# A change to a kernel

A Trainium2 kernel in raw Bass. Each change is traced through the code before it is run; then its result is given, and at the end why.

## The inputs

From the reference program:

~~~python
D_MODEL = 1024
BATCH = 1
SEQ = 256
DEPTH = 1
RET_WIDTH = D_MODEL
RET_HEADS = 8
RET_HEAD_DIM = RET_WIDTH // RET_HEADS
RET_CHUNK = 128
ROPE_BASE = 10000.0
LRU_WIDTH = D_MODEL
LRU_BLOCKS = 8
LRU_BLOCK_DIM = LRU_WIDTH // LRU_BLOCKS
LRU_C = 8.0
CONV_WIDTH = 4
MIX_WIDTH = RET_WIDTH + LRU_WIDTH
IN_SPLITS = (RET_WIDTH, 2 * RET_WIDTH, 3 * RET_WIDTH, 4 * RET_WIDTH, 4 * RET_WIDTH + LRU_WIDTH)
IN_WIDTH = 4 * RET_WIDTH + 2 * LRU_WIDTH
NORM_EPS = 1e-6
D_MIX = D_MODEL
HEAD_DIM = 64
ATTN_WIDTH = D_MIX // 2
CONV_WIDTH_2 = D_MIX // 4
POOL_WIDTH = D_MIX - ATTN_WIDTH - CONV_WIDTH_2
N_ATTN_HEADS = ATTN_WIDTH // HEAD_DIM
POOL_WINDOWS = (2, 4, 8, 16)
N_POOL_GROUPS = len(POOL_WINDOWS)
POOL_GROUP = POOL_WIDTH // N_POOL_GROUPS
CONV_K = 3
MOBA_BLOCK = 256
MOBA_TOP_K = 3
NUM_BUCKETS = 32
MAX_DISTANCE = 1024
D_FF = ((8 * D_MODEL // 3 + 255) // 256) * 256
IN_COLS = 3 * ATTN_WIDTH + 3 * CONV_WIDTH_2 + POOL_WIDTH
DEEPNORM_ALPHA = (2.0 * DEPTH) ** 0.25
def setup_inputs(seed=0):
    out = dict(first_inputs(seed))
    for name, value in second_inputs(seed + 1).items():
        if name != "x":
            out[name + "_2"] = value
    for name, value in third_inputs(seed + 2).items():
        if name != "x":
            out[name + "_3"] = value
    return out
def setup_inputs(seed=0):
    import zlib
    import numpy as np
    out = dict(_drawn_inputs(seed))
    spreads = {}
    factors = {'conv_b': 3.721,
     'gate_a_b': 8.0,
     'gate_x_b': 8.0,
     'mem_norm_3': 8.0,
     'ffn1_norm_3': 5.315,
     'xattn_norm_3': 8.0,
     'ffn2_norm_3': 5.523,
     'rwkv_w1_3': 8.0,
     'rwkv_w2_3': 8.0,
     'rwkv_a0_3': 6.872,
     'rwkv_k_k_3': 8.0,
     'rwkv_k_a_3': 5.341,
     'rwkv_ln_w_3': 6.423,
     'rwkv_ln_b_3': 8.0,
     'gmlp_v_norm_3': 33.467,
     'gmlp_b_s_3': 5.336}
    for name, (base, spread) in spreads.items():
        noise = np.random.default_rng([zlib.crc32(name.encode()), seed]).standard_normal(out[name].shape)
        drawn = base * np.exp(spread * noise) if base else spread * noise
        out[name] = __import__('jax').numpy.asarray(drawn.astype(out[name].dtype))
    for name, factor in factors.items():
        out[name] = (out[name] * factor).astype(out[name].dtype)
    return out
~~~

## The kernel

This version passes the check below. Parts that the changes do not touch are left out, as marked.

~~~python
import math
from contextlib import ExitStack
import numpy as np
import concourse.bass as bass
from concourse import mybir
F32 = mybir.dt.float32
ALU = mybir.AluOpType
ACT = mybir.ActivationFunctionType
AX = mybir.AxisListType
P = 128
T = 256
C = 1024
# ... lines 13 to 30 left out
    unit, bank, out = 0, 0, {}
    for name, np_, nd in stages:
        out[name] = (unit, bank)
        unit, bank = unit + np_ + nd, bank + np_
# ... lines 35 to 51 left out
def constants():
# ... lines 53 to 60 left out
    out["mean_h"] = (half / 64.0).astype(f)
    out["centre_h"] = (np.eye(P, dtype=f) - out["mean_h"]).astype(f)
# ... lines 63 to 128 left out
class Ctx:
    def __init__(self, nc, ctx, io):
        self.nc, self.io = nc, io
        self.S = Sems(nc, ctx)
# ... lines 133 to 141 left out
        self.eps = sb("eps", [P, 4])
# ... lines 143 to 157 left out
        self.ps = ctx.enter_context(nc.psum_tensor("ps", [P, 8, 512], F32))
    def p(self, name, j=0, n=1):
        return self.par[:, PCOL[name] + j:PCOL[name] + j + n]
    def c(self, name):
        a, b = CCOL[name]
        return self.con[:, a:b]
# ... lines 164 to 231 left out
def d_unit(c, pe, n, x2, first, last, j=None, before={}):
    c.wait_loaded(pe, n, j)
    w = c.ring[:, n % UNITS, :].rearrange("p (k n) -> p k n", k=2)
    for m in range(KB):
        if m in before:
            before[m]()
        for k in range(2):
            mm = c.nc.tensor.matmul(c.ps[:, 4 + m // 2, (m % 2) * T:(m % 2) * T + T],
                                    w[:, k, m * P:m * P + P], x2(k),
                                    start=first and k == 0 and m % 2 == 0, stop=last and k == 1,
# ... lines 242 to 255 left out
def try_root(c, act, n):
    c.nc.scalar.activation(c.std[:, 0:1], c.eps[:, 0:1], ACT.Sqrt).then_inc(c.S["std_tried"], 1)
# ... lines 258 to 271 left out
def rms_root(c, act, k):
    act.wait_ge(c.S["mean_sq_ready"], k + 1)
    c.nc.scalar.activation(c.std[:, 0:T], c.ps[:, 4, 0:T], ACT.Sqrt, bias=c.eps[:, 0:1])\
        .then_inc(c.S["std_ready"], 1)
def lone_root(c, act, k):
    act.wait_ge(c.S["mean_sq_ready"], k + 1)
    c.nc.scalar.activation(c.small[:, 232:234], c.ps[:, 4, 0:2], ACT.Sqrt, bias=c.eps[:, 0:1])\
# ... lines 279 to 285 left out
    mm = c.nc.tensor.matmul
# ... lines 287 to 294 left out
        ins = mm(c.ps[:, 4, T + n * P:T + n * P + P], c.small[:, 234 + n:235 + n].to_broadcast([P, P]), c.c("ident"),
                 start=True, stop=True)
# ... lines 297 to 300 left out
        mm = c.nc.tensor.matmul(c.ps[:, 4, 0:T], c.c("mean_c"), c.sq[:, b, :], start=b == 0, stop=b == 1)
# ... lines 302 to 409 left out
def prepare_weights(c, pool, name, part=slice(None)):
    S, v = c.S, c.nc.gpsimd
    i = FAST_ORDER.index(name)
    end = FAST_Z[FAST_ORDER[i + 1]] if i + 1 < len(FAST_ORDER) else len(FAST_UNIT)
    for z in range(FAST_Z[name], end)[part]:
# ... lines 415 to 433 left out
def fast_products(c, pe, n, z, pairs, xs, ts, g, first, last, before_t=None, token_major=False,
                  before_last=None, between=None):
    mm = c.nc.tensor.matmul
# ... lines 437 to 443 left out
    for b, group in enumerate((("p1", "p2", "p6", "p3"), ("p5", "p7", "p4"))):
        if b and between:
            between()
        for i, p in enumerate(group):
            if p == "p6" and before_t:
                before_t()
            for j, k in enumerate(pairs):
# ... lines 451 to 453 left out
                ins = mm(fast_bank(c, g, b)[:, i * P:i * P + P], *(sides[::-1] if token_major else sides),
                         start=first and i == 0 and j == 0, stop=last and j == len(pairs) - 1,
# ... lines 456 to 463 left out
    S = c.S
# ... lines 465 to 506 left out
def copy_first(c, act, g):
    act.wait_ge(c.S["fast_bank0"], g + 1)
    c.nc.scalar.activation(first_product(c, g), fast_bank(c, g, 0)[:, 0:P], ACT.Copy).then_inc(c.S["fast_p1"], 1)
def fast_scalar(c, act, name, f):
    S, nc = c.S, c.nc
    _, q0 = PLAN[name]
    g = FAST_G[name]
    def first(g):
        copy_first(c, act, g)
    for i in range(FFI):
        if i == 0:
            c.wait_read(act, q0)
        else:
            first(g)
# ... lines 521 to 525 left out
        if i:
            first(g + 1)
# ... lines 528 to 531 left out
    for b in range(4):
        first(g + b)
# ... lines 534 to 539 left out
    v, S = c.nc.vector, c.S
# ... lines 541 to 565 left out
    S, v = c.S, c.nc.vector
# ... lines 567 to 596 left out
    S, r = c.S, RESID.index(name)
# ... lines 598 to 625 left out
NK = {name: i for i, name in enumerate(NORMS)}
# ... lines 627 to 635 left out
HR = {name: 4 * i + 4 for i, name in enumerate(RESID)}
DPROJ = ["b1_out", "b2_out", "b2_ffn"] + [n for n in RESID[1:] if n not in ("gm_out", "l0_xo", "l1_xo")]
def b1_scalar(c, act):
    S, nc, W = c.S, c.nc, c.work
# ... lines 640 to 647 left out
    def lru_gates(n):
# ... lines 649 to 652 left out
        bank = c.ps[:, 6 + n % 2, :]
        nc.scalar.activation(tmp[:, 0, :], bank[:, 0:T], ACT.Tanh, scale=0.5,
                             bias=c.small[:, 64 + n:65 + n]).then_inc(S["b1_gate_r"], 1)
        nc.scalar.activation(tmp[:, 1, :], bank[:, T:2 * T], ACT.Tanh, scale=0.5,
                             bias=c.small[:, 72 + n:73 + n]).then_inc(S["b1_gate_i"], 1)
        act.wait_ge(S["b1_gate_r"], n + 1)
        for s, (col, f) in enumerate(((80, ACT.Exp), (88, ACT.Tanh), (80, ACT.Tanh), (96, ACT.Exp))):
            nc.scalar.activation(tmp[:, 2 + s, :], tmp[:, 0, :], f, scale=c.small[:, col + n:col + n + 1],
                                 bias=c.small[:, col + n:col + n + 1]).then_inc(S["b1_gate_ready"], 1)
    n0, q0 = PLAN["b1_q"]
    for u in range(8):
# ... lines 664 to 666 left out
        else:
            copy_first(c, act, u - 2)
# ... lines 669 to 679 left out
    for u in range(4):
        copy_first(c, act, 6 + u)
# ... lines 682 to 698 left out
    nc.scalar.activation(W[7][:, :, :], W[7][:, :, :], ACT.Sqrt).then_inc(S["b1_lru_act"], 1)
    for p in range(5):
        gate(2 * p if p < 4 else 7)
        if p > 0:
            act.wait_ge(S["b1_var"], p)
            nc.scalar.activation(W[9][:, 2 * p - 2:2 * p, :],
                                 c.ps[:, 7, :].rearrange("p (m t) -> p m t", m=2), ACT.Sqrt,
                                 bias=c.eps[:, 0:1]).then_inc(S["b1_var_read"], 1)
# ... lines 707 to 716 left out
    S, nc, W = c.S, c.nc, c.work
# ... lines 718 to 816 left out
def b1_vector(c, dve, ch):
    S, nc, W = c.S, c.nc, c.work
    v = nc.vector
    for i, e in enumerate((EPS, 1e-5, 64e-5)):
        ch.step(v.memset(c.eps[:, i:i + 1], e))
# ... lines 822 to 976 left out
            lru_out(1)
    lru_out(2)
    lru_out(3)
    add_residual(c, dve, "b1_out", PLAN["b1_out"][0] + 7, 1.0)
    rms_vector(c, dve, "b1_out", c.h)
ALPHA = 2.0 ** 0.25
def at(v, step, j):
    return v if j is None else j * step + v
def ln_tensor(c, pe, k):
    S, mm = c.S, c.nc.tensor.matmul
    def mean():
        pe.wait_ge(S["ln_sum"], 6 * k + 3)
        for b in range(2):
            ins = mm(c.ps[:, 4, 0:T], c.c("mean_c"), c.sq[:, b, :], start=b == 0, stop=b == 1)
        ins.then_inc(S["ln_mean"], 1)
    def variance():
        pe.wait_ge(S["ln_sum"], 6 * k + 6)
        for b in range(2):
            ins = mm(c.ps[:, 5, 0:T], c.c("mean_c"), c.sq[:, b, :], start=b == 0, stop=b == 1)
        ins.then_inc(S["ln_var"], 1)
    mem_unit(c, pe, 4 * k, between=mean)
    mem_unit(c, pe, 4 * k + 1, between=variance)
    mem_unit(c, pe, 4 * k + 2)
    mem_unit(c, pe, 4 * k + 3)
LN_SQUARES = (None, 6, 7, 5)
def ln_square(c, b):
    if b == 0:
        return c.sq[:, 0:2, :]
    return c.ps[:, LN_SQUARES[b], :].rearrange("p (m t) -> p m t", m=2)
def ln_rstd(c):
    return c.ps[:, 4, T:2 * T]
def ln_scalar(c, act, k):
    S = c.S
    A = c.nc.scalar.activation
    g = FAST_G[("mem_k", "mem_v")[k]]
    for b in range(4):
        act.wait_ge(S["ln_centred"], 8 * k + 2 * b + 2)
        A(ln_square(c, b), c.h[:, 2 * b:2 * b + 2, :], ACT.Square).then_inc(S["ln_sq"], 1)
    copy_first(c, act, g)
    act.wait_ge(S["ln_var"], k + 1)
    A(c.std[:, 0:T], c.ps[:, 5, 0:T], ACT.Sqrt, bias=c.eps[:, 1:2]).then_inc(S["ln_std"], 1)
    def kept(u):
        if k == 0:
            return
        act.wait_ge(S["fast_read"], g + u + 1)
        A(token_view(c.work[9])[:, :, u * 256:u * 256 + 256].rearrange("p t (i n) -> p i t n", i=2),
          c.hid[:, u % 2, :].rearrange("p (i t n) -> p i t n", i=2, t=2), ACT.Copy).then_inc(S["mem_v_kept"], 1)
    def shifted(b):
        act.wait_ge(S["ln_scaled"], 8 * k + b + 1)
# ... lines 1026 to 1034 stand in the diff
            gains(c, NK["l0_ffn1"], b // 2)
    kept(1)
    for u in (2, 3):
        copy_first(c, act, g + u)
        kept(u)
def ln_vector(c, dve, k, n, gain, ch):
    S, v = c.S, c.nc.vector
    for b in range(4):
        if k == 0:
            wait_bank(c, dve, "b2_out", n, b)
            new = c.ps[:, 4 + b, :]
        else:
            g, new = FAST_G["b2_ffn"] + 2 * FFI + b, c.t1[:, b % 2, :]
            fast_sum(c, dve, g, new, lambda: wait_bank(c, dve, "b2_ffn", n, b), ch)
            dve.wait_ge(S["fast_read"], g + 1)
        v.scalar_tensor_tensor(
            out=c.h[:, 2 * b:2 * b + 2, :], in0=c.h[:, 2 * b:2 * b + 2, :], scalar=ALPHA,
            in1=new.rearrange("p (m t) -> p m t", m=2), op0=ALU.mult, op1=ALU.add)\
            .then_inc(S["ln_x"], 1)
        if b:
            dve.wait_ge(S["ln_x"], 4 * k + b + 1)
            if b > 1:
                dve.wait_ge(S["ln_sum"], 6 * k + b - 1)
            v.tensor_tensor(c.sq[:, 0:2, :], c.h[:, 0:2, :] if b == 1 else c.sq[:, 0:2, :],
                            c.h[:, 2 * b:2 * b + 2, :], ALU.add).then_inc(S["ln_sum"], 1)
    dve.wait_ge(S["ln_mean"], k + 1)
    for b in range(KB):
        v.tensor_tensor(c.h[:, b, :], c.h[:, b, :], c.ps[:, 4, 0:T], ALU.subtract)\
            .then_inc(S["ln_centred"], 1)
    for b in range(1, 4):
        dve.wait_ge(S["ln_sq"], 4 * k + b + 1)
        if b > 1:
            dve.wait_ge(S["ln_sum"], 6 * k + 3 + b - 1)
        v.tensor_tensor(c.sq[:, 0:2, :], c.sq[:, 0:2, :], ln_square(c, b), ALU.add).then_inc(S["ln_sum"], 1)
    name = ("mem_k", "mem_v")[k]
    g0, n0 = FAST_G[name], PLAN[name][0]
    def summed(u):
        out = c.hid[:, u % 2, :] if k else c.work[8][:, 2 * u:2 * u + 2, :].rearrange("p j t -> p (j t)")
        if k and u >= 2:
            dve.wait_ge(S["mem_v_kept"], u - 1)
        fast_sum(c, dve, g0 + u, out, lambda: c.wait_done(dve, n0 + u), ch)
    def scaled(b):
        v.scalar_tensor_tensor(out=c.h[:, b, :], in0=c.h[:, b, :], scalar=c.p(gain, b), in1=ln_rstd(c),
                               op0=ALU.mult, op1=ALU.mult).then_inc(S["ln_scaled"], 1)
    def folded_in(b):
        add_squares(c, dve, NK["l0_ffn1"], b)
    summed(0)
    dve.wait_ge(S["ln_std"], k + 1)
    ch.step(v.reciprocal(ln_rstd(c), c.std[:, 0:T]))
# ... lines 1084 to 1100 left out
    W = c.work
# ... lines 1102 to 1116 left out
    S, nc, V, mm = c.S, c.nc, b2_views(c), c.nc.tensor.matmul
# ... lines 1118 to 1187 left out
        ins = mm(c.ps[:, 5, b * T:b * T + T], c.wpool[:, b, :], V.pooled[:, b, :], start=True, stop=True)
# ... lines 1189 to 1203 left out
    name, S = "mem_k" if u < 4 else "mem_v", c.S
# ... lines 1205 to 1218 left out
def b2_scalar(c, act):
    S, nc, V = c.S, c.nc, b2_views(c)
# ... lines 1221 to 1235 left out
    for s in range(11):
        if s < 8:
            act.wait_ge(S["b2_max"], s + 1)
            lg = V.logit[s % 4]
            nc.scalar.activation(lg[:, 0:P], lg[:, 0:P], ACT.Exp, bias=c.small[:, 2 * s:2 * s + 1],
                                 accum_out=c.small[:, 32 + 2 * s:33 + 2 * s]).then_inc(S["b2_exp"], 1)
            nc.scalar.activation(lg[:, P:384], lg[:, P:384], ACT.Exp, bias=c.small[:, 2 * s + 1:2 * s + 2],
# ... lines 1243 to 1262 left out
def b2_vector(c, dve, ch):
    S, nc, V = c.S, c.nc, b2_views(c)
# ... lines 1265 to 1273 left out
    bias = c.table
# ... lines 1275 to 1302 left out
    for s in range(9):
# ... lines 1304 to 1313 left out
        if s < 8:
# ... lines 1315 to 1318 left out
            v.scalar_tensor_tensor(out=lg, in0=c.ps[:, 4 + s % 2, 0:384], scalar=0.125, in1=bias[:, s, :],
# ... lines 1320 to 1337 left out
        ins = v.tensor_scalar(V.mix[:, 6 + b, :], c.ps[:, 5, b * T:b * T + T], c.p("pool_scale_2", b), None,
                              ALU.mult)
# ... lines 1340 to 1353 left out
def conv_scalar(c, act, V):
    S, nc = c.S, c.nc
    n0, q0 = PLAN["b2_ffn"]
    def tap0(i, g):
# ... lines 1358 to 1360 left out
        for m in range(2):
            nc.scalar.activation(V.cv[2 * g + i % 2][:, m, :], src[:, m * T:m * T + T], ACT.Identity,
                                 scale=conv_column(c, "ffn_conv_w_2", 2, i, g, m),
                                 bias=conv_column(c, "ffn_conv_b_2", 0, i, g, m)).then_inc(S["b2_tap0"], 1)
# ... lines 1365 to 1367 left out
    for i in range(FFI):
        copy_first(c, act, FAST_G["b2_ffn"] + 2 * i)
# ... lines 1370 to 1372 left out
        copy_first(c, act, FAST_G["b2_ffn"] + 2 * i + 1)
# ... lines 1374 to 1378 left out
    for b in range(4):
        copy_first(c, act, FAST_G["b2_ffn"] + 2 * FFI + b)
def conv_vector(c, dve, V, ch):
    S, v = c.S, c.nc.vector
# ... lines 1383 to 1445 left out
    S, nc, W, mm = c.S, c.nc, c.work, c.nc.tensor.matmul
# ... lines 1447 to 1513 left out
def xattn_scalar(c, act, i, r):
    S, nc, W = c.S, c.nc, c.work
# ... lines 1516 to 1521 left out
    copy_first(c, act, g0)
# ... lines 1523 to 1529 left out
    for s in range(7):
        if s == 3:
            probabilities_kept(1)
        if s < 4:
            act.wait_ge(S["x_max"], 4 * i + s + 1)
            for n in range(2):
                nc.scalar.activation(W[2][:, 2 * s + n, :], c.bank(q0 + s)[:, n * T:n * T + T], ACT.Exp,
                                     scale=1.0 / 16, bias=c.small[:, 4 * s + n:4 * s + n + 1],
                                     accum_out=c.small[:, 32 + 4 * s + n:33 + 4 * s + n])\
                    .then_inc(S["x_exp"], 1)
        if s == 1:
            copy_first(c, act, g0 + 1)
# ... lines 1542 to 1550 left out
    for b in range(4):
        copy_first(c, act, g0 + 2 + b)
# ... lines 1553 to 1556 left out
    S, W, v, m = c.S, c.work, c.nc.vector, c.small
# ... lines 1558 to 1609 left out
    S, W, mm = c.S, c.work, c.nc.tensor.matmul
# ... lines 1611 to 1662 left out
def gmlp_scalar(c, act):
    S, nc, W = c.S, c.nc, c.work
# ... lines 1665 to 1674 left out
    for u in range(8):
        copy_first(c, act, g0 + u)
# ... lines 1677 to 1687 left out
    nc.scalar.activation(c.small[:, 4:6], c.small[:, 2:4], ACT.Sqrt).then_inc(S["gm_std"], 1)
    def gelu(u):
        copy_first(c, act, g0 + 8 + u)
# ... lines 1691 to 1709 left out
    for b in range(4):
        copy_first(c, act, g0 + 14 + b)
# ... lines 1712 to 1714 left out
def gmlp_vector(c, dve, ch):
    S, W, v, m = c.S, c.work, c.nc.vector, c.small
# ... lines 1717 to 1741 left out
    for part in range(4):
        for n in range(2):
            sl = (slice(None), slice(2 * part, 2 * part + 2), slice(None))
# ... lines 1745 to 1794 left out
def rw_views(c):
    W = c.work
# ... lines 1797 to 1799 left out
    class V:
# ... lines 1801 to 1809 left out
        low, inv = W[2], W[6]
        invt_parts = (blocks(c.hid[:, :, :].rearrange("p a b -> p (a b)")), blocks(tab[:, 0:1024]))
        zed_parts = tuple(blocks(t[:, :, :].rearrange("p a b -> p (a b)")) for t in (c.th, c.t1))
        gk = gv = x1 = W[1]
        rk, rb, a1, mt, rt = W[0], W[4], c.sq, W[2], W[7]
        state = [t.rearrange("p (b i) -> p b i", b=8) for t in (c.th[:, 0, :], c.th[:, 1, :], c.t1[:, 0, :])]
        pend = c.small[:, 160:192].rearrange("p (b n) -> p b n", b=8)
        neg_ka = c.small[:, 192:200]
    return V
def rw_invt(V, b):
    return V.invt_parts[b // 4][:, b % 4, :]
def rw_zed(V, b):
    return V.zed_parts[b // 4][:, b % 4, :]
def half(e):
    return slice(64 * e, 64 * e + 64)
def slot(n, e):
    return slice(128 * n + 64 * e, 128 * n + 64 * e + 64)
def in_bank(b, n, e):
    return slice(256 * (b % 2) + 128 * n + 64 * e, 256 * (b % 2) + 128 * n + 64 * e + 64)
def chunk(ch):
    return slice(64 * ch, 64 * ch + 64)
def problems(g):
    return [(b, n, e, cc) for b in (2 * g, 2 * g + 1) for n in range(2) for e in range(2) for cc in range(2)]
def rw_flat(x):
    return x.rearrange("p b (s t) -> p (b s) t", t=64)
def rw_split(x):
    return x.rearrange("p b (n r t) -> p r (b n) t", n=2, r=2)
def two_banks(c, first, step, i, width):
    banks = c.ps[:, first:first + step + 1:step, 0:4 * width]
    return banks.rearrange("p r (s x) -> p r s x", x=width)[:, :, :, 64 * i:64 * i + 64]
def solve_step(kind, l, i):
    return 8 * (l - 1) + {"t": (1, 2, 4, 5), "z": (3, 6), "q": (7, 8)}[kind][i]
def mask_step(kind, l, g):
    return 8 * (l - 1) + {"z": 0, "q": 4}[kind] + g + 1
def solve_banks(l):
    return (0, 4) if l % 2 else (4, 0)
def halves(j):
    return [(b, n, e, cc) for b in range(4 * j, 4 * j + 4) for n in range(2) for e in range(2) for cc in range(2)]
def at_slot(b, n):
    return slice(128 * (b % 4) + 64 * n, 128 * (b % 4) + 64 * n + 64)
def bonus_bank(p):
    return 0 if p else 6
def vt_bank(g):
    return (3, 4, 5, 0)[g]
def gv_bank(g):
    return (4, 5, 2, 3)[g]
def post_bank(g):
    return (4, 6, 0, 2)[g]
def solved_bank(c, bank):
# ... lines 1859 to 1864 stand in the diff
    ident = c.c("ident")
    pe.wait_ge(S["h_ready"], HR["l0_ffn1"] - 1)
    lone_tensor(c, pe, NK["l0_mix"])
    n0, q0 = PLAN["rw_r"]
    first_two_units(c, pe, n0, q0, W[1], S["rw_mix"])
    for u in range(2, 4):
        p_unit(c, pe, n0 + u, q0 + u, W[1])
    pe.wait_ge(S["lora_loaded"], 80)
    pe.wait_ge(S["rw_mix"], 48)
    for k in range(KB):
        mm(c.ps[0:64, 4, 0:T], V.lora1[:, k, 0:64], W[4][:, k, :], start=k == 0, stop=k == KB - 1)
        mm(c.ps[64:128, 4, 0:T], V.lora1[:, k, 64:128], W[5][:, k, :], start=k == 0, stop=k == KB - 1)
    for k in range(KB):
        i = k % 4
        mm(c.ps[32 * i:32 * i + 32, 6, 0:T], V.lora1[:, k, 256:288], W[6][:, k, :], start=k < 4, stop=k >= 4)
    for k in range(KB):
        ins = mm(c.ps[:, 5, 0:T], V.lora1[:, k, 128:256], W[6][:, k, :], start=k == 0, stop=k == KB - 1)
    ins.then_inc(S["rw_lora_mm"], 1)
    def gate_tail():
        pe.wait_ge(S["rw_lora_g"], 1)
        mm(c.ps[:, 7, 0:T], c.c("sum_4"), c.sq[:, 4, :], start=True, stop=True).then_inc(S["rw_lora_mm"], 1)
    def low_rank(p):
        if p == 0:
            pe.wait_ge(S["rw_lora_act"], 4)
            pe.wait_ge(S["rw_lora_g"], 3)
        else:
            pe.wait_ge(S["rw_z_read"], 6 * p)
        blocks = [(4 + 2 * i, slice((2 * p + i) * P, (2 * p + i) * P + P)) for i in range(2)]
        for b0, o in blocks:
            mm(c.ps[:, b0, 0:T], V.lora_wa[0:64, o], c.sq[0:64, 0, :], start=True, stop=True)
            mm(c.ps[:, b0 + 1, 0:T], V.lora_wa[64:128, o], c.sq[64:128, 0, :], start=True, stop=True)
        for b0, o in blocks:
            mm(c.ps[:, b0, T:2 * T], V.lora_g[:, o], c.sq[:, 1, :], start=True, stop=False, skip_group_check=True)
        for i, (b0, o) in enumerate(blocks):
            rows = slice(32 * i, 32 * i + 32)
            mm(c.ps[:, b0, T:2 * T], V.lora_gt[rows, o], c.sq[rows, 2, :], start=False, stop=True,
               skip_group_check=True).then_inc(S["rw_z_mm"], 1)
    def head_sums(g):
        pe.wait_ge(S["rw_kk_sq"], g + 1)
        if g == 0:
            pe.wait_ge(S["rw_z_read"], 24)
        for b in (2 * g, 2 * g + 1):
            ins = mm(c.ps[:, 4 + g, (b % 2) * T:(b % 2) * T + T], c.c("sum_h"), V.norm[:, b, :], start=True, stop=True)
        ins.then_inc(S["rw_kk_sum"], 1)
    n0, q0 = PLAN["rw_k"]
    inside, behind = ((), (1,), (3,), ()), ((0,), (2,), (), ())
    for u in range(4):
        p_unit(c, pe, n0 + u, q0 + u, W[2], between=gate_tail if u == 0 else lambda: [low_rank(p) for p in inside[u]])
        for p in behind[u]:
            low_rank(p)
        if u > 1:
            head_sums(2 * u - 4)
            if u == 2:
                head_sums(1)
    n0, q0 = PLAN["rw_v"]
    for u in range(4):
        p_unit(c, pe, n0 + u, q0 + u, W[3])
        if u == 0:
            head_sums(3)
# ... lines 1924 to 1930 stand in the diff
        ins.then_inc(S["rw_rk_sum"], 1)
    pe.wait_ge(S["rw_norm"], 4)
    bonus_sum(0)
    for u in range(4):
        c.wait_read(pe, PLAN["rw_v"][1] + u)
    for g in range(4):
        for b in (2 * g, 2 * g + 1):
            for n in range(2):
                ins = mm(c.ps[:, vt_bank(g), in_bank(b, n, 0).start:in_bank(b, n, 1).stop],
                         W[2][:, b, n * P:n * P + P], c.c("centre_h"), start=True, stop=True)
        ins.then_inc(S["rw_vt_mm"], 1)
    for p in range(4):
        two = (2 * p, 2 * p + 1)
        every = problems(p)
        if p:
            bonus_sum(p)
        pe.wait_ge(S["rw_tilde"], 4 * p + 2)
        for b, n, e, cc in every:
            ch = 2 * n + cc
            ins = mm(c.ps[half(cc), 1 + e, 128 * (b % 2) + 64 * n:128 * (b % 2) + 64 * n + 64],
                     W[0][half(e), b, chunk(ch)], W[4][half(e), b, chunk(ch)], start=True, stop=True)
        ins.then_inc(S["rw_pair"], 1)
        pe.wait_ge(S["rw_tilde"], 4 * p + 3)
        if p == 0:
            pe.wait_ge(S["rw_copied"], 2)
        else:
            pe.wait_ge(S["rw_masked"], p)
            pe.wait_ge(S["rw_mats"], 3 * p - 2)
        for b, n, e, cc in every:
            ch = 2 * n + cc
            out = c.ps[half(cc), 3 + e, 256 * (b % 2) + 128 * n:256 * (b % 2) + 128 * n + 128]
# ... lines 1962 to 1969 stand in the diff
        ins.then_inc(S["rw_pair"], 1)
        pe.wait_ge(S["rw_bonus"], p + 1)
        if p == 0:
            pe.wait_ge(S["rw_copied"], 4)
        for b in two:
            for n in range(2):
                ins = tr(c.ps[:, 0, in_bank(b, n, 0).start:in_bank(b, n, 1).stop], W[0][:, b, n * P:n * P + P], ident)
        ins.then_inc(S["rw_pair"], 1)
        pe.wait_ge(S["rw_tilde"], 4 * p + 4)
        if p:
            pe.wait_ge(S["rw_mats"], 3 * p)
        for b, n, e, cc in every:
            ch = 2 * n + cc
            out = c.ps[half(cc), 6 + e, 256 * (b % 2) + 128 * n:256 * (b % 2) + 128 * n + 128]
            ins = mm(out.rearrange("p (a t) -> p a t", a=2), W[1][half(e), b, chunk(ch)],
                     c.big[half(e), 0:8:7, b, chunk(ch)], start=True, stop=True)
        ins.then_inc(S["rw_pair"], 1)
        pe.wait_ge(S["rw_copied"], 4 + 4 * p + 2)
        for b in two:
            for n in range(2):
                ins = tr(c.ps[:, 5, in_bank(b, n, 0).start:in_bank(b, n, 1).stop], W[1][:, b, n * P:n * P + P], ident)
        ins.then_inc(S["rw_pair"], 1)
    for g in range(4):
        if g == 0:
            pe.wait_ge(S["rw_mats"], 10)
        elif g == 1:
            pe.wait_ge(S["rw_copied"], 4 + 16)
        elif g == 3:
            pe.wait_ge(S["rw_mats"], 12)
        for b, n, e, cc in problems(g):
            ins = mm(c.ps[half(cc), gv_bank(g), in_bank(b, n, e)], V.gk[half(cc), b, slot(n, e)], V.vt[half(cc), b, slot(n, e)],
                     start=True, stop=True)
        ins.then_inc(S["rw_post_mm"], 1)
    for l in range(1, 6):
        turned, z_base = solve_banks(l)
        for j in range(2):
            if l == 1:
                pe.wait_ge(S["rw_eye"], 2 * j + 2)
                if j == 1:
                    pe.wait_ge(S["rw_copied"], 24)
                    pe.wait_ge(S["rw_mats"], 12)
            for g in (2 * j, 2 * j + 1):
                if l > 1:
                    pe.wait_ge(S["rw_inv"], mask_step("q", l - 1, g))
                for b in (2 * g, 2 * g + 1):
                    for n in range(2):
                        ins = tr(c.ps[:, turned + g, in_bank(b, n, 0).start:in_bank(b, n, 1).stop],
                                 V.inv[:, b, n * P:n * P + P], ident)
                ins.then_inc(S["rw_solve_mm"], 1)
            if l == 1 and j == 0:
                pe.wait_ge(S["rw_copied"], 20 + 2)
# ... lines 2021 to 2024 left out
        for j in range(2):
            pe.wait_ge(S["rw_copied"], 24 + 4 * (l - 1) + 2 * j + 2)
# ... lines 2027 to 2039 left out
    for g in range(4):
        pe.wait_ge(S["rw_copied"], 44 + g + 1)
        pe.wait_ge(S["rw_post"], 0 + g + 1)
        for b, n, e, cc in problems(g):
            ch = 2 * n + cc
            out = c.ps[half(e), post_bank(g) + cc, 256 * (b % 2) + 128 * n:256 * (b % 2) + 128 * n + 128]
            ins = mm(out.rearrange("p (a t) -> p a t", a=2), V.a1[half(cc), b, slot(n, e)],
                     c.big[half(cc), 3:5, b, slot(n, e)], start=True, stop=True)
        ins.then_inc(S["rw_post_mm"], 1)
    def y_products(j, left, right, first=False):
        for b in range(4 * j, 4 * j + 4):
            for n in range(2):
                for e in range(2):
                    for cc in range(2):
                        at = 128 * (b % 4) + 64 * n
                        ins = mm(c.ps[half(e), 4 + 2 * j + cc, at:at + 64], left[half(cc), b, slot(n, e)],
                                 right[half(cc), b, slot(n, e)], start=first and b % 4 == 0 and n == 0,
                                 stop=False, skip_group_check=True)
        return ins
    def s_products(ch, left, right, first=False):
        n, cc = ch // 2, ch % 2
        for b in range(KB):
            for e in range(2):
                ins = mm(c.ps[half(e), ch, 64 * b:64 * b + 64], left[half(cc), b, slot(n, e)],
                         right[half(cc), b, slot(n, e)], start=first and b == 0,
                         stop=ch == 0 and not first, skip_group_check=True)
        return ins
    def s_base(ch):
        s_products(ch, V.kt, V.vt, True)
        s_products(ch, V.bt, V.x1).then_inc(S["rw_q" if ch == 0 else "rw_s_base"], 1)
    def s_carry(ch):
        pe.wait_ge(S["rw_s_base"], ch)
        pe.wait_ge(S["rw_state"], ch)
        for b in range(KB):
            for e in range(2):
                ins = mm(c.ps[half(e), ch, 64 * b:64 * b + 64], V.mt[half(e), b, chunk(ch)],
                         V.state[ch - 1][half(e), b, :], start=False, stop=True, skip_group_check=True)
        ins.then_inc(S["rw_q"], 1)
    def y_state(ch, j):
        n, cc = ch // 2, ch % 2
        for b in range(4 * j, 4 * j + 4):
            for e in range(2):
                at = 128 * (b % 4) + 64 * n
                ins = mm(c.ps[half(e), 4 + 2 * j + cc, at:at + 64], V.state[ch - 1][half(e), b, :],
                         V.rt[half(e), b, chunk(ch)], start=False, stop=True, skip_group_check=True)
        return ins
    pe.wait_ge(S["rw_copied"], 48 + 2)
    pe.wait_ge(S["rw_post"], 4 + 2)
    y_products(0, V.vt, V.rk, True)
# ... lines 2089 to 2115 stand in the diff
    for u in range(2):
        first_d_unit(c, pe, n0 + u, lambda k: W[7][:, 2 * u + k, :], S["rw_out"], 2 * u)
    for u in range(2, 4):
        pe.wait_ge(S["rw_out"], u + 3)
        d_unit(c, pe, n0 + u, lambda k: W[7][:, 2 * u + k, :], False, u == 3)
def rw_scalar(c, act):
    S, nc, W, V = c.S, c.nc, c.work, rw_views(c)
    A = nc.scalar.activation
    lone_root(c, act, NK["l0_mix"])
    def projected(name, u, dst):
        n0, q0 = PLAN[name]
        c.wait_done(act, n0 + u)
        c.read(A(dst[:, 2 * u:2 * u + 2, :], c.bank(q0 + u).rearrange("p (m t) -> p m t", m=2), ACT.Copy), q0 + u)
    def all_done(name):
        for u in range(4):
            c.wait_done(act, PLAN[name][0] + u)
    def root(g):
        act.wait_ge(S["rw_kk_sum"], g + 1)
        A(V.norm[:, 2 * g:2 * g + 2, :], c.ps[:, 4 + g, :].rearrange("p (m t) -> p m t", m=2),
          ACT.Sqrt).then_inc(S["rw_norm"], 1)
    def less_one(b):
        act.wait_ge(S["rw_z_read"], 3 * b + 2)
        A(W[6][:, b, :], W[4][:, b, :], ACT.Identity, scale=c.p("rwkv_k_a_3", b), bias=V.neg_ka[:, b:b + 1])\
            .then_inc(S["rw_ka"], 1)
    def low_rank(b):
        b0 = 4 + 2 * (b % 2)
        act.wait_ge(S["rw_z_mm"], b + 1)
        A(V.rate[:, b, :], c.ps[:, b0, 0:T], ACT.Sigmoid, bias=c.p("rwkv_w0_3", b)).then_inc(S["rw_z_read"], 1)
        A(W[4][:, b, :], c.ps[:, b0 + 1, 0:T], ACT.Sigmoid, bias=c.p("rwkv_a0_3", b)).then_inc(S["rw_z_read"], 1)
        A(W[5][:, b, :], c.ps[:, b0, T:2 * T], ACT.Copy).then_inc(S["rw_z_read"], 1)
        less_one(b)
    for u in range(4):
        projected("rw_r", u, W[7])
    act.wait_ge(S["rw_lora_mm"], 1)
    A(c.sq[:, 4, :], c.ps[:, 6, 0:T], ACT.Copy).then_inc(S["rw_lora_g"], 1)
    A(c.sq[0:64, 0, :], c.ps[0:64, 4, 0:T], ACT.Tanh).then_inc(S["rw_lora_act"], 1)
    A(c.sq[64:128, 0, :], c.ps[64:128, 4, 0:T], ACT.Copy).then_inc(S["rw_lora_act"], 1)
    A(c.sq[:, 3, :], c.ps[:, 5, 0:T], ACT.Tanh, scale=0.5).then_inc(S["rw_lora_g"], 1)
    act.wait_ge(S["rw_lora_mm"], 2)
    A(c.sq[:, 5, :], c.ps[:, 7, 0:T], ACT.Tanh, scale=0.5).then_inc(S["rw_lora_g"], 1)
    def key(u):
        projected("rw_k", u, W[1])
        act.wait_ge(S["rw_kk"], 2 * u + 2)
        A(V.norm[:, 2 * u:2 * u + 2, :], W[0][:, 2 * u:2 * u + 2, :], ACT.Square).then_inc(S["rw_kk_sq"], 1)
    all_done("rw_r")
    key(0)
    for b in (0, 1, 2, 3):
        low_rank(b)
    key(1)
    for b in (4, 5, 6, 7):
# ... lines 2166 to 2174 left out
    def exps(p):
        pair = slice(2 * p, 2 * p + 2)
        act.wait_ge(S["rw_rk"], 2 * p + 2)
        if p >= 2:
            act.wait_ge(S["rw_tilde"], 4 * (p - 1))
        A(V.grow[p % 2], c.xn[:, pair, :], ACT.Exp, scale=DECAY_SCALE).then_inc(S["rw_exp"], 1)
        A(c.xn[:, pair, :], c.xn[:, pair, :], ACT.Exp, scale=-DECAY_SCALE).then_inc(S["rw_exp"], 1)
    def evict(p):
        pair = slice(2 * p, 2 * p + 2)
        act.wait_ge(S["rw_bonus"], p + 1)
        act.wait_ge(S["rw_pair"], 6 * p + 1)
        A(rw_split(V.low[:, pair, :]), two_banks(c, 1, 1, 0, 64), ACT.Copy).then_inc(S["rw_copied"], 1)
        for dst, bank, v in ((V.bt, 5, 3), (V.at, 0, 4), (V.kt, 5, 6)):
            act.wait_ge(S["rw_pair"], 6 * p + v)
            A(dst[:, pair, :], c.ps[:, bank, :].rearrange("p (b x) -> p b x", b=2), ACT.Copy)\
                .then_inc(S["rw_copied"], 1)
    exps(0)
    exps(1)
    projected("rw_v", 1, W[2])
    projected("rw_v", 2, W[2])
    exps(2)
    exps(3)
    projected("rw_v", 3, W[2])
    for g in range(4):
        act.wait_ge(S["rw_vt_mm"], g + 1)
        act.wait_ge(S["rw_keyed"], g + 1)
        A(V.vt[:, 2 * g:2 * g + 2, :], c.ps[:, vt_bank(g), :].rearrange("p (b x) -> p b x", b=2), ACT.Copy)\
            .then_inc(S["rw_copied"], 1)
    for p in range(4):
        evict(p)
    for g in range(4):
        act.wait_ge(S["rw_post_mm"], 0 + g + 1)
        A(V.gv[:, 2 * g:2 * g + 2, :], c.ps[:, gv_bank(g), :].rearrange("p (b x) -> p b x", b=2), ACT.Copy)\
            .then_inc(S["rw_copied"], 1)
    for l in range(1, 6):
        for g in range(4):
            act.wait_ge(S["rw_solve_mm"], solve_step("t", l, g))
            A(V.invt_parts[g // 2][:, 2 * (g % 2):2 * (g % 2) + 2, :],
              c.ps[:, solve_banks(l)[0] + g, :].rearrange("p (b x) -> p b x", b=2), ACT.Copy)\
                .then_inc(S["rw_copied"], 1)
    for g in range(4):
        act.wait_ge(S["rw_post_mm"], 4 + g + 1)
        A(both_solved(c, 2 * g), solved_bank(c, post_bank(g)), ACT.Copy, scale=-1.0).then_inc(S["rw_copied"], 1)
    for g in range(4):
        act.wait_ge(S["rw_post"], 4 + g + 1)
        A(rw_split(V.mt[:, 2 * g:2 * g + 2, :]), two_banks(c, post_bank(g), 1, 0, 128), ACT.Copy)\
            .then_inc(S["rw_copied"], 1)
    try_root(c, act, 3)
    for i, (j, cc) in enumerate(((0, 0), (1, 0), (0, 1), (1, 1))):
# ... lines 2224 to 2235 stand in the diff
        v.scalar_tensor_tensor(out=W[1 + i][:, b, :], in0=W[0][:, b, :],
                               scalar=c.p("rwkv_mu_3", 8 * m + b), in1=c.pad[:, b, 1:T + 1],
                               op0=ALU.mult, op1=ALU.add).then_inc(S["rw_mix"], 1)
    ch.step(v.memset(c.pad[:, :, 0:1], 0.0))
    rstd = lone_recip(c, dve, NK["l0_mix"])
    dve.wait_ge(S["xg_ready"], 8 * GAINED.index("l0_mix") + 8)
    for b in range(KB):
        v.tensor_tensor(c.pad[:, b, 1:T + 1], c.xg[:, b, :], rstd, ALU.mult).then_inc(S["xn_ready"], 1)
        dve.wait_ge(S["xn_ready"], 8 * NK["l0_mix"] + b + 1)
        ch.step(v.tensor_tensor(W[0][:, b, :], c.pad[:, b, 0:T], c.pad[:, b, 1:T + 1], ALU.subtract))
        mix(0, 0, b)
    for i, m in ((1, 2), (2, 3), (3, 1), (4, 4), (5, 5)):
        for b in range(KB):
            mix(i, m, b)
    ch.step(v.tensor_scalar(V.neg_ka, c.p("rwkv_k_a_3", 0, 8), -1.0, None, ALU.mult))
    dve.wait_ge(S["rw_lora_g"], 2)
    v.tensor_scalar(c.sq[:, 1, :], c.sq[:, 3, :], 1.0, 0.5, ALU.add, ALU.mult).then_inc(S["rw_lora_act"], 1)
    dve.wait_ge(S["rw_lora_g"], 3)
    v.tensor_scalar(c.sq[:, 2, :], c.sq[:, 5, :], 1.0, 0.5, ALU.add, ALU.mult).then_inc(S["rw_lora_act"], 1)
    def unit_keys(g):
        sl = (slice(None), slice(2 * g, 2 * g + 2), slice(None))
        dve.wait_ge(S["rw_norm"], g + 1)
        dve.wait_ge(S["rw_kk_sq"], g + 1)
        ch.step(v.tensor_scalar(V.norm[sl], V.norm[sl], 1e-12, None, ALU.max))
        ch.step(v.reciprocal(V.norm[sl], V.norm[sl]))
        v.tensor_tensor(W[0][sl], W[0][sl], V.norm[sl], ALU.mult).then_inc(S["rw_keyed"], 1)
    def scaled_keys(u):
        c.wait_read(dve, PLAN["rw_k"][1] + u)
        for b in (2 * u, 2 * u + 1):
            v.tensor_scalar(W[0][:, b, :], W[1][:, b, :], c.p("rwkv_k_k_3", b), None, ALU.mult)\
                .then_inc(S["rw_kk"], 1)
    _, qr = PLAN["rw_r"]
    for u in range(4):
        c.wait_read(dve, qr + u)
    dve.wait_ge(S["rw_mix"], 48)
    def key_free(b):
        dve.wait_ge(S["rw_z_read"], 3 * b + 2)
        c.wait_read(dve, PLAN["rw_k"][1] + b // 2)
        ch.step(v.tensor_tensor_scan(c.xn[:, b, :], c.c("reset"), V.rate[:, b, :], 0.0, ALU.mult, ALU.add))
        dve.wait_ge(S["rw_ka"], b + 1)
        ch.step(v.scalar_tensor_tensor(out=W[1][:, b, :], in0=W[6][:, b, :], scalar=1.0,
                                       in1=W[1][:, b, :], op0=ALU.add, op1=ALU.mult))
        v.scalar_tensor_tensor(out=W[6][:, b, :], in0=W[7][:, b, :], scalar=c.p("rwkv_r_k_3", b),
                               in1=W[1][:, b, :], op0=ALU.mult, op1=ALU.mult).then_inc(S["rw_rk"], 1)
    def keyed(p):
        sl = (slice(None), slice(2 * p, 2 * p + 2), slice(None))
        dve.wait_ge(S["rw_keyed"], p + 1)
        dve.wait_ge(S["rw_ka"], 2 * p + 2)
# ... lines 2284 to 2306 left out
    def mats(p):
# ... lines 2308 to 2312 left out
        v.tensor_tensor(rw_split(V.rb[sl]), two_banks(c, 3, 1, 1, 128), masked("upto"), ALU.mult)\
# ... lines 2314 to 2318 left out
        v.tensor_tensor(rw_split(V.gk[sl]), two_banks(c, 6, 1, 0, 128), masked("before"), ALU.mult)\
# ... lines 2320 to 2340 left out
    for p in range(4):
        mats(p)
        if p < 3:
            bonus(p + 1)
    def two_blocks(first, g):
        return c.ps[:, first + 2 * (g // 2):first + 2 * (g // 2) + 2, 256 * (g % 2):256 * (g % 2) + 256]\
            .rearrange("p r (s t) -> p r s t", t=64)
    for l in range(1, 6):
        turned, z_base = solve_banks(l)
        level = masked(f"level{LEVELS[l]}")
        for j in range(2):
            dve.wait_ge(S["rw_solve_mm"], solve_step("z", l, j))
            for g in (2 * j, 2 * j + 1):
                x = rw_split(V.zed_parts[j][:, 2 * (g % 2):2 * (g % 2) + 2, :])
                v.tensor_tensor(x, two_blocks(z_base, g), level, ALU.mult).then_inc(S["rw_inv"], 1)
        for j in range(2):
            dve.wait_ge(S["rw_solve_mm"], solve_step("q", l, j))
            for g in (2 * j, 2 * j + 1):
                x = rw_split(V.inv[:, 2 * g:2 * g + 2, :])
                v.tensor_tensor(x, x, two_blocks(turned, g), ALU.subtract).then_inc(S["rw_inv"], 1)
        if l < 5:
            for b in (2 * l - 2, 2 * l - 1):
                ch.step(v.scalar_tensor_tensor(out=V.bonus[:, b, :], in0=V.bonus[:, b, :],
                                               scalar=c.p("rwkv_ln_b_3", b), in1=W[5][:, b, :],
                                               op0=ALU.add, op1=ALU.mult))
                ch.step(v.tensor_scalar(W[5][:, b, :], W[5][:, b, :], c.p("rwkv_ln_w_3", b), None, ALU.mult))
    for g in range(4):
        dve.wait_ge(S["rw_post_mm"], 4 + g + 1)
        v.tensor_scalar(both_solved(c, 2 * g + 1), solved_bank(c, post_bank(g) + 1), -1.0, None, ALU.mult)\
            .then_inc(S["rw_post"], 1)
    for g in range(4):
        dve.wait_ge(S["rw_post_mm"], 8 + g + 1)
        x = rw_split(V.rt[:, 2 * g:2 * g + 2, :])
        v.tensor_tensor(x, x, two_banks(c, post_bank(g), 1, 1, 128), ALU.add).then_inc(S["rw_post"], 1)
    for i in range(3):
        end = V.pend[:, :, i:i + 1].to_broadcast([P, 8, 64])
        q = c.ps[:, i, :].rearrange("p (b i) -> p b i", b=8)
        dve.wait_ge(S["rw_q"], i + 1)
        if i == 0:
            v.tensor_tensor(V.state[0], q, end, ALU.mult).then_inc(S["rw_state"], 1)
        else:
            ch.step(v.tensor_tensor(V.state[i], V.state[i - 1], q, ALU.add))
            v.tensor_tensor(V.state[i], V.state[i], end, ALU.mult).then_inc(S["rw_state"], 1)
        dve.wait_ge(S["rw_state"], i + 1)
    for i, (j, cc) in enumerate(((0, 0), (1, 0), (0, 1), (1, 1))):
        dve.wait_ge(S["rw_y_sq"], i + 1)
        gate = rw_split(W[5][:, 4 * j:4 * j + 4, :])[:, cc]
        v.tensor_tensor(gate, gate, c.ps[:, 4 + 2 * j + cc, :].rearrange("p (s t) -> p s t", t=64), ALU.mult)\
# ... lines 2389 to 2397 stand in the diff
    add_residual(c, dve, "rw_out", PLAN["rw_out"][0] + 3, 1.0)
def b3_scalar(c, act):
    rms_root(c, act, NK["l0_ffn1"])
    fast_scalar(c, act, "l0_ffn1", 1)
    rw_scalar(c, act)
    xattn_scalar(c, act, 0, RESID.index("rw_out"))
    ffn3(c, "l0_ffn2", 2)[0](act)
    ffn3(c, "l1_ffn1", 3)[0](act)
    gmlp_scalar(c, act)
    xattn_scalar(c, act, 1, None)
    ffn3(c, "l1_ffn2", 4)[0](act)
    lone_root(c, act, NK["final"])
def b3_tensor(c, pe):
    ffn3(c, "l0_ffn1", 1)[1](pe)
    pe.wait_ge(c.S["late_loaded"], 32)
    rw_tensor(c, pe)
    xattn_tensor(c, pe, 0)
    ffn3(c, "l0_ffn2", 2)[1](pe)
    ffn3(c, "l1_ffn1", 3)[1](pe)
    gmlp_tensor(c, pe)
    xattn_tensor(c, pe, 1)
    ffn3(c, "l1_ffn2", 4)[1](pe)
    pe.wait_ge(c.S["h_ready"], HR["l1_ffn2"] - 1)
    lone_tensor(c, pe, NK["final"])
def b3_vector(c, dve, ch):
    ffn3(c, "l0_ffn1", 1)[2](dve, ch)
    rw_vector(c, dve, ch)
    xattn_vector(c, dve, 0, ch)
    ffn3(c, "l0_ffn2", 2)[2](dve, ch)
    ffn3(c, "l1_ffn1", 3)[2](dve, ch)
    gmlp_vector(c, dve, ch)
    xattn_vector(c, dve, 1, ch)
    ffn3(c, "l1_ffn2", 4)[2](dve, ch)
    rstd = lone_recip(c, dve, NK["final"])
    dve.wait_ge(c.S["xg_ready"], 8 * GAINED.index("final") + 8)
    rstd = rstd.rearrange("p (a t) -> p a t", a=1).to_broadcast([P, 2, T])
    for b in range(4):
        c.nc.vector.tensor_tensor(c.h[:, 2 * b:2 * b + 2, :], c.xg[:, 2 * b:2 * b + 2, :], rstd, ALU.mult)\
            .then_inc(c.S["xn_ready"], 1)
def skewed(flat, offset, n):
    return bass.AP(tensor=flat.tensor, offset=flat.offset + offset,
                   ap=[[383, P], [P * 384, 8], [1, n]])
def build(nc, x, params, consts, late_consts, stream, decay, gates, rel_bias, w_pool, bias_rows, mem, lora1,
          lora_wa, lora_g, spatial, spatial_b, out):
    with ExitStack() as ctx:
        c = Ctx(nc, ctx, None)
        S = c.S
        c.spatial, c.spatial_b, c.decay = spatial, spatial_b, decay
# ... lines 2446 to 2467 left out
        def _(act):
            act.dma_start(c.con[:, 0:N_COMMON], consts[:, 0:N_COMMON]).then_inc(S["common_loaded"], 16)
            act.wait_ge(S["b1_pad"], 1)
            nc.scalar.activation(c.std[:, 0:1], c.eps[:, 0:1], ACT.Sqrt).then_inc(S["std_tried"], 1)
# ... lines 2472 to 2613 left out
~~~

## The check

Each version is built for the chip and then run in the instruction-level simulator with its race detector on. The run must end, and the outputs must be finite and agree with the reference within bounds. A version can fail by a data race, a semaphore race, a deadlock, NaN or inf, wrong values, a read of memory that it has not written, or a refusal by the build. The simulator fills memory that was never written with NaN and refuses most reads of bytes that still belong to an earlier tile. The race detector takes semaphore waits and drains, with what follows from them, as order. Queue order serves between TensorE's matmuls and transposes, except in the row-tile case below; on another engine it does not order a compute instruction's write after an earlier compute instruction's read, whatever the distance. It also counts as data races, when nothing orders them, two engines on one PSUM bank and 32-partition quadrant, reads included; two matmuls from different row tiles of one tiling mode into one bank and quadrant; and two Pool instructions in which different Q7 cores both read or both write the same 16 partitions, the cores being counted from each operand's start partition. A wait on an engine's compute instruction covers its earlier compute instructions. Most reads of SBUF or PSUM bytes last written under another tensor's name are refused, padding included.

## Change 1, to the kernel above

~~~diff
--- before.py
+++ after.py
@@ -1026,9 +1026,11 @@
         A(c.h[:, b, :], c.h[:, b, :], ACT.Identity, bias=c.p(("ln1_b_2", "ln2_b_2")[k], b)).then_inc(S["ln_out"], 1)
     kept(0)
     for b in range(KB):
-        if b == 4:
+        if b == 4 and k == 0:
             copy_first(c, act, g + 1)
         shifted(b)
+        if b == 3 and k == 1:
+            copy_first(c, act, g + 1)
         if k and b % 2:
             act.wait_ge(S["ln_out"], 8 * k + b + 1)
             squares(c, NK["l0_ffn1"], b // 2, c.h)
@@ -1859,6 +1861,7 @@
     return c.ps[:, bank, :].rearrange("p (s i t) -> p s i t", i=2, t=64)
 def both_solved(c, b):
     return c.big[:, 1:NWORK + 1:NWORK - 1, b, :].rearrange("p i (s t) -> p s i t", t=64)
+HEAD_ROOTS = [(0, 1), (1, 1), (2, 2), (4, 2), (6, 2)]
 def rw_tensor(c, pe):
     S, nc, W, V, mm = c.S, c.nc, c.work, rw_views(c), c.nc.tensor.matmul
     tr = nc.tensor.transpose
@@ -1924,7 +1927,7 @@
     def bonus_sum(p):
         pe.wait_ge(S["rw_rk"], 2 * p + 2)
         if p:
-            pe.wait_ge(S["rw_copied"], 4 + 4 * p)
+            pe.wait_ge(S["rw_copied"], 4 + 4 * (p - 1) + 3)
         for b in (2 * p, 2 * p + 1):
             ins = mm(c.ps[:, bonus_bank(p), (b % 2) * T:(b % 2) * T + T], c.c("sum_h"), W[6][:, b, :],
                      start=True, stop=True)
@@ -1962,8 +1965,7 @@
             ins = mm(out.rearrange("p (a t) -> p a t", a=2), W[4][half(e), b, chunk(ch)],
                      c.big[half(e), 0:8:7, b, chunk(ch)], start=True, stop=True)
         ins.then_inc(S["rw_pair"], 1)
-        if p == 0:
-            pe.wait_ge(S["rw_copied"], 3)
+        pe.wait_ge(S["rw_copied"], 4 + 4 * p if p else 3)
         for b in two:
             for n in range(2):
                 ins = tr(c.ps[:, 5, in_bank(b, n, 0).start:in_bank(b, n, 1).stop], W[4][:, b, n * P:n * P + P], ident)
@@ -2089,27 +2091,28 @@
     pe.wait_ge(S["rw_copied"], 48 + 3)
     pe.wait_ge(S["rw_post"], 4 + 3)
     s_base(0)
+    s_base(1)
     y_products(1, V.vt, V.rk, True)
-    s_base(1)
     pe.wait_ge(S["rw_copied"], 48 + 4)
     pe.wait_ge(S["rw_post"], 4 + 4)
     s_carry(1)
     s_base(2)
-    y_products(0, V.x1, V.rb)
+    y_products(0, V.x1, V.rb).then_inc(S["rw_y_base"], 1)
     s_carry(2)
     y_products(1, V.x1, V.rb).then_inc(S["rw_y_base"], 1)
-    pe.wait_ge(S["rw_y_base"], 1)
     for j in range(2):
+        pe.wait_ge(S["rw_y_base"], j + 1)
         y_state(1, j)
-    for j in range(2):
         y_state(2, j).then_inc(S["rw_y"], 1)
     pe.wait_ge(S["rw_state"], 3)
     for j in range(2):
         y_state(3, j).then_inc(S["rw_y"], 1)
-    for g in range(4):
-        pe.wait_ge(S["rw_y_sq"], 3 + g // 2)
-        for b in (2 * g, 2 * g + 1):
-            ins = mm(c.ps[:, g, (b % 2) * T:(b % 2) * T + T], c.c("mean_h"), W[6][:, b, :], start=True, stop=True)
+    for i, (first, n) in enumerate(HEAD_ROOTS):
+        pe.wait_ge(S["rw_y_sq"], 3 + first // 4)
+        if i == 4:
+            pe.wait_ge(S["rw_gn_std"], 1)
+        for m in range(n):
+            ins = mm(c.ps[:, i % 4, m * T:m * T + T], c.c("mean_h"), W[6][:, first + m, :], start=True, stop=True)
         ins.then_inc(S["rw_var"], 1)
     n0, _ = PLAN["rw_out"]
     pe.wait_ge(S["rw_gated"], 4)
@@ -2224,12 +2227,12 @@
         act.wait_ge(S["rw_y"], i + 1)
         A(rw_split(W[6][:, 4 * j:4 * j + 4, :])[:, cc], c.ps[:, 4 + 2 * j + cc, :].rearrange("p (s t) -> p s t", t=64),
           ACT.Square).then_inc(S["rw_y_sq"], 1)
-    def head_root(g):
-        act.wait_ge(S["rw_var"], g + 1)
-        A(W[2][:, 2 * g:2 * g + 2, :], c.ps[:, g, :].rearrange("p (m t) -> p m t", m=2), ACT.Sqrt,
+    def head_root(i, first, n):
+        act.wait_ge(S["rw_var"], i + 1)
+        A(W[2][:, first:first + n, :], c.ps[:, i % 4, 0:n * T].rearrange("p (m t) -> p m t", m=n), ACT.Sqrt,
           bias=c.eps[:, 2:3]).then_inc(S["rw_gn_std"], 1)
-    for g in range(4):
-        head_root(g)
+    for i, (first, n) in enumerate(HEAD_ROOTS):
+        head_root(i, first, n)
 def rw_vector(c, dve, ch):
     S, W, V, v = c.S, c.work, rw_views(c), c.nc.vector
     def mix(i, m, b):
@@ -2389,9 +2392,12 @@
             .then_inc(S["rw_gated"], 1)
     dve.wait_ge(S["rw_gated"], 4)
     for g in range(4):
-        dve.wait_ge(S["rw_gn_std"], g + 1)
+        if g:
+            dve.wait_ge(S["rw_gn_std"], g + 2)
         for part in ((slice(2 * g, 2 * g + 1), slice(2 * g + 1, 2 * g + 2)) if g < 2 else (slice(2 * g, 2 * g + 2),)):
             sl = (slice(None), part, slice(None))
+            if g == 0:
+                dve.wait_ge(S["rw_gn_std"], part.start + 1)
             ch.step(v.reciprocal(W[2][sl], W[2][sl]))
             ch.step(v.tensor_tensor(W[5][sl], W[5][sl], W[2][sl], ALU.mult))
             v.tensor_tensor(W[7][sl], W[5][sl], V.bonus[sl], ALU.add).then_inc(S["rw_out"], 1)
~~~

### Trace

1. The hunks, in order.
 - a. `ln_scalar`: for k = 1, `copy_first(c, act, g + 1)` moves from before `shifted(4)` to directly after `shifted(3)`. Touches `fast_bank0`, `fast_p1`, `ln_out`.
 - b. New constant `HEAD_ROOTS`: five groups (first, n).
 - c. `bonus_sum`: the `rw_copied` wait drops from 4+4p to 4+4(p−1)+3; bank 0 for p ≥ 1.
 - d. The wait before the `W[4]` transposes into bank 5 now applies to every p: 3, 8, 12, 16.
 - e. `s_base(1)` before `y_products(1, V.vt, V.rk, True)`; `rw_y_base` is incremented twice; the `y_state` loops are merged. Banks 1, 4–7.
 - f. Variance matmuls in five groups into bank `i % 4`; new wait `rw_gn_std` ≥ 1; `rw_var` counts to 5.
 - g. `head_root` follows the five groups; `rw_gn_std` counts to 5.
 - h. VectorE waits on `rw_gn_std` renumbered.

2. Hunk a. For k = 0 the sequence is unchanged. For k = 1 it was `shifted(3)`, `wait_ge(ln_out, 12)`, `squares`, `gains`, `copy_first(g+1)`; now the copy precedes the squares of pair 1. Does the earlier wait on `fast_bank0` ≥ g+2 block something TensorE needs? That count belongs to `mem_unit(c, pe, 4 * k + 1, between=variance)`, whose printed wait is `ln_sum` ≥ 12, fed by `ln_sq` increments issued at the top of `ln_scalar`. The squares of pair 1 come later than all of these. Is the destination free? `kept(0)` waits `fast_read` ≥ g+1 = 1 past the group index and precedes the loop in both versions. The bodies of `fast_products`, `first_product`, `squares` and `gains` are left out.

3. Counts of `rw_copied`: the four `V.vt` copies give 1–4. `evict(p)` gives `V.low` 4+4p+1, `V.bt` (bank 5) +2, `V.at` (bank 0) +3, `V.kt` (bank 5) +4. All come from ScalarE alone. `evict(3)` ends at 20 and the `V.gv` copies at 24, which agrees with `pe.wait_ge(S["rw_copied"], 24)`.

4. Hunk c. `bonus_sum(p)` writes bank 0, whose last ScalarE reader is the `V.at` copy of `evict(p-1)`, count 4+4(p−1)+3: 7, 11, 15. The new wait is exactly that value. VectorE's bonus read of bank 0 for p−1 ≥ 1 preceded `pe.wait_ge(S["rw_bonus"], p + 1)` of the previous trip; for p = 1 the earlier `V.vt` read of bank 0 is count 4 ≤ 7. Bank 0 is free.

5. What else did the old wait (8, 12, 16) cover? Only the `V.kt` copy of p−1, which reads bank 5 and writes `V.kt`. Between `bonus_sum(p)` and the bank-5 transposes TensorE writes banks 0, 1, 2, 3, 4. Banks 1 and 2 were read by the `V.low` copy, 4+4(p−1)+1, below the new wait. Banks 3 and 4 keep `rw_masked` and `rw_mats` waits. TensorE's SBUF reads there are blocks 2p, 2p+1, while the copy writes `dst[:, pair, :]` of blocks 2p−2, 2p−1. The definition of `V.kt` is left out; if it lay in `W[6]`, `W[0]`, `W[4]` or `c.big`, the blocks would still differ.

6. Hunk d. Bank 5 is next written by the `W[4]` transposes, now behind `rw_copied` ≥ 8, 12, 16, the `V.kt` copy of p−1. For p = 0 the value 3 is the `V.vt` copy from `vt_bank(2)` = 5. Can count 8 be reached? The `V.kt` copy of p = 0 waits `rw_pair` ≥ 6, issued in trip 0. No cycle arises.

7. Hunk e, the swap. `s_base(1)` writes bank 1, `y_products(1, ..., True)` banks 6 and 7; both stood behind the same waits (`rw_copied` ≥ 51, `rw_post` ≥ 7). Those cover `post_bank` 4, 6, 0 for g = 0, 1, 2, that is banks 4–5, 6–7, 0–1. Does a row-tile conflict appear? `s_base(0)` uses rows `half(0)` into bank 0, `s_base(1)` rows `half(1)` into bank 1: different banks. `y_products` sends cc to bank 4+2j+cc, one row tile per bank. The Trainium skill, page "PSUM — Partial Sum Buffer", reports the collision of different row tiles of one tiling mode within one bank and quadrant.

8. Hunk e, the y banks. `y_products(j)` writes bank 4+2j+cc, partitions `half(e)`, from rows `half(cc)`; `y_state` writes the same partitions from rows `half(e)`. Row tiles differ where e ≠ cc, so a semaphore is needed. For j = 0: `rw_y_base` ≥ 1 is incremented by the last matmul of `y_products(0, V.x1, V.rb)`, and covers earlier TensorE work on banks 4, 5. For j = 1: ≥ 2 covers banks 6, 7. The two increments are on one engine; the skill page "TensorE: Matmul & The Clock Gate" states that matmuls end in program order, so each wait value has one meaning. All `y_state` writes to a given partition half use the same row tile.

9. State operands. `y_state(1, j)` reads `state[0]`, `y_state(2, j)` `state[1]`; `s_carry(2)` already waited `rw_state` ≥ 2. `y_state(3)` keeps ≥ 3. The `rw_y` order is banks 4 and 6+0... in numbers: `y_state(2,0)` → bank 5? ch = 2 gives cc = 0, so bank 4, then bank 6; ch = 3 gives banks 5, 7. This matches ((0,0),(1,0),(0,1),(1,1)).

10. New overlap: after `rw_y` = 1, ScalarE squares bank 4 and VectorE then reads it, while TensorE runs `y_state(1, 1)` (bank 7) and `y_state(2, 1)` (bank 6). Bank 4's writers are ch = 2 (done); bank 5's `y_state(1, 0)` is earlier still. After `rw_y` = 2, bank 6 is read while ch = 3 writes 5 and 7. No bank is shared.

11. Hunk f by hand. i=0: block 0, bank 0, columns 0:256, wait `rw_y_sq` ≥ 3. i=1: block 1, bank 1, ≥ 3. i=2: blocks 2, 3, bank 2, ≥ 3. i=3: blocks 4, 5, bank 3, ≥ 4. i=4: blocks 6, 7, bank 0, ≥ 4. Blocks 0–3 of `W[6]` are complete at square 3 (j=0, cc=1), blocks 4–7 at square 4. Bank 0 is reused at i = 4 after `pe.wait_ge(S["rw_gn_std"], 1)`, the root that read it. That root needs `rw_var` ≥ 1 only, so the wait is met. VectorE's reads of banks 0–2 for the states precede `rw_state` ≥ 3. Each matmul has `start=True, stop=True`; a second start clears bits, and the data remain.

12. Hunk g. `c.ps[:, i % 4, 0:n * T]` with m = n has shape [128, n, 256], equal to `W[2][:, first:first + n, :]`; for n = 1 only the written columns 0:256 are read. All eight blocks are written once. Root 4 waits `rw_var` ≥ 5. The `W[2]` writes sit behind the same chain as before.

13. Hunk h. `rw_gn_std`: 1 block 0, 2 block 1, 3 blocks 2–3, 4 blocks 4–5, 5 blocks 6–7. g=0 waits 1, then 2; g=1 waits 3; g=2 waits 4; g=3 waits 5. Each matches. `rw_out` still counts 6, as `u + 3` for u = 3 requires.

14. Later writers of banks 0–3: the last root now reads bank 0 instead of bank 3. `d_unit` writes banks 4–7 behind `rw_gated` ≥ 4. At u = 3 TensorE waits `rw_out` ≥ 6, which follows VectorE's wait on `rw_gn_std` ≥ 5, so all roots precede `xattn_tensor`. `first_d_unit` is left out; the old `rw_gn_std` ≥ 1 came before `rw_out` 1, as it does now.

15. Weighing. Every renumbered count matches its producer and no fault follows from the printed lines. The riskiest new accesses are the rewrite of bank 0 at i = 4, closed by `pe.wait_ge(S["rw_gn_std"], 1)`, and the bank-5 transposes, closed by `pe.wait_ge(S["rw_copied"], 4 + 4 * p if p else 3)`. The remaining doubt is hunk a, whose helpers are left out. The version should pass.

Verdict before the run: it passes the check (chance of passing: 88 in 100).

### Result

The version passed the check. It also gave the right result on a Trainium2 chip.

## Why change 1 passed

A near version failed with a data race:

~~~text
PsumBankConflict: PSUM bank conflict (core 0): Activation READ(ps) and the earlier PE WRITE(ps) both use PSUM bank 0, partitions 0-31, and nothing orders them: the earlier instruction is PE instruction #4800 and engine Activation is only synchronized with PE instructions through #4799.
Prior Instruction I-6959 :  PE Matmult out=[dt.float32@ps_set+256:[[4096, 128], [1, 256]]] in=[dt.float32@sb_work_set+12544:[[22528, 128], [1, 256]], dt.float32@sb_con_set+384:[[2688, 128], [1, 128]]] start_tensor_calc=True stop_tensor_calc=True tile_size=(128, 128) tile_position=(0, 0)  update:S[rw_var]++1
[cut]
~~~

From that version to this one:

~~~diff
--- before.py
+++ after.py
@@ -2108,9 +2108,11 @@
     for j in range(2):
         y_state(3, j).then_inc(S["rw_y"], 1)
-    for g in range(4):
-        pe.wait_ge(S["rw_y_sq"], 3 + g // 2)
-        for b in (2 * g, 2 * g + 1):
-            mm(c.ps[:, g, (b % 2) * T:(b % 2) * T + T], c.c("mean_h"), W[6][:, b, :], start=True, stop=True)\
-                .then_inc(S["rw_var"], 1)
+    for i, (first, n) in enumerate(HEAD_ROOTS):
+        pe.wait_ge(S["rw_y_sq"], 3 + first // 4)
+        if i == 4:
+            pe.wait_ge(S["rw_gn_std"], 1)
+        for m in range(n):
+            ins = mm(c.ps[:, i % 4, m * T:m * T + T], c.c("mean_h"), W[6][:, first + m, :], start=True, stop=True)
+        ins.then_inc(S["rw_var"], 1)
     n0, _ = PLAN["rw_out"]
     pe.wait_ge(S["rw_gated"], 4)
@@ -2226,10 +2228,10 @@
         A(rw_split(W[6][:, 4 * j:4 * j + 4, :])[:, cc], c.ps[:, 4 + 2 * j + cc, :].rearrange("p (s t) -> p s t", t=64),
           ACT.Square).then_inc(S["rw_y_sq"], 1)
-    def head_root(b, n):
-        act.wait_ge(S["rw_var"], b + n)
-        A(W[2][:, b:b + n, :], c.ps[:, b // 2, b % 2 * T:(b % 2 + n) * T].rearrange("p (m t) -> p m t", m=n),
-          ACT.Sqrt, bias=c.eps[:, 2:3]).then_inc(S["rw_gn_std"], 1)
-    for b, n in HEAD_ROOTS:
-        head_root(b, n)
+    def head_root(i, first, n):
+        act.wait_ge(S["rw_var"], i + 1)
+        A(W[2][:, first:first + n, :], c.ps[:, i % 4, 0:n * T].rearrange("p (m t) -> p m t", m=n), ACT.Sqrt,
+          bias=c.eps[:, 2:3]).then_inc(S["rw_gn_std"], 1)
+    for i, (first, n) in enumerate(HEAD_ROOTS):
+        head_root(i, first, n)
 def rw_vector(c, dve, ch):
     S, W, V, v = c.S, c.work, rw_views(c), c.nc.vector
~~~

The easiest place to break was the variance tail: TensorE writes the head variances into PSUM while ScalarE roots them. The Trainium skill, page "PSUM — Partial Sum Buffer", states that two engines on one bank and quadrant collide even at disjoint columns.

The near version put blocks 0 and 1 in bank 0 through `c.ps[:, g, (b % 2) * T:(b % 2) * T + T]` and incremented `rw_var` after every matmul. With the group (0, 1), `act.wait_ge(S["rw_var"], b + n)` waits for 1 only. ScalarE could then read columns 0:256 while block 1's matmul wrote columns 256:512. The message fits: I-6959 writes `ps_set+256` in bank 0 and updates `rw_var`, and Activation is synchronized only through #4799, one short of #4800. The reading instruction is cut from the message; it is likely the first root.

This version gives each group one bank, `c.ps[:, i % 4, m * T:m * T + T]`, and `ins.then_inc(S["rw_var"], 1)` sits on the group's last matmul. Blocks 0 and 1 go to banks 0 and 1. The fifth group returns to bank 0, behind `pe.wait_ge(S["rw_gn_std"], 1)`; removing that wait is not run. The original kernel was safe because each root waited for both matmuls of its bank.

The trace in hindsight. Steps 11 and 12 decided it: they laid out banks 0, 1, 2, 3, 0 and closed the reuse of bank 0 with the `rw_gn_std` wait. Step 11 listed the separate banks for blocks 0 and 1 without naming the collision they avoid. Step 10 has one false phrase, "Bank 4's writers are ch = 2": `y_products(0, ...)` also writes bank 4; ch = 2 is the last matmul writer before the square. Step 2 is also wrong that the body of `fast_products` is left out: part of it is printed. Steps 2, 4, 5 and 14 rested on left-out lines (`fast_products`, `bonus`, `V.kt`, `first_d_unit`). The run settles those doubts, the moved `copy_first` among them.

To carry over. When a PSUM result is handed over in finer pieces so that a reader starts earlier, check that no later matmul writes the same bank and quadrant while the read can run, even at other columns. Where a bank is reused, look for the wait on the earlier read.
